# A change to a kernel

A Trainium2 kernel in Tile. Each change is traced through the code before it is run; then its result is given, and at the end why.

## The inputs

From the reference program:

~~~python
D_MODEL = 1024
BATCH = 1
SEQ = 2048
DEPTH = 1
MIX_WIDTH = D_MODEL
GLA_WIDTH = MIX_WIDTH // 2
GLA_HEADS = 4
GLA_DV = GLA_WIDTH // GLA_HEADS
GLA_DK = GLA_DV // 2
GLA_KEY_WIDTH = GLA_HEADS * GLA_DK
GATE_RANK = 16
GATE_TAU = 16.0
CHUNK = 64
FNET_WIDTH = MIX_WIDTH - GLA_WIDTH
FNET_GROUPS = 4
FNET_GDIM = FNET_WIDTH // FNET_GROUPS
LN_EPS = 1e-5
RMS_EPS = 1e-6
DEEPNORM_ALPHA = (2.0 * DEPTH) ** 0.25
DEEPNORM_BETA = (8.0 * DEPTH) ** -0.25
_SPLITS = [GLA_KEY_WIDTH,
           GLA_KEY_WIDTH,
           GLA_WIDTH,
           GATE_RANK,
           GATE_RANK,
           GLA_WIDTH,
           FNET_WIDTH,
           FNET_WIDTH]
IN_WIDTH = sum(_SPLITS)
_OFFSETS = list(np.cumsum(_SPLITS)[:-1])
kernel_name = "hybrid_gla_fnet_deepnorm_encoder"
_drawn_inputs = setup_inputs
def setup_inputs(seed: int = 0) -> dict:
    key = jax.random.key(seed)
    ks = jax.random.split(key, 12)
    x = jax.random.normal(ks[0], (BATCH, SEQ, D_MODEL), jnp.float32)
    w_in = jax.random.normal(ks[1], (DEPTH, D_MODEL, IN_WIDTH), jnp.float32) * D_MODEL ** -0.5
    v0, v1 = 2 * GLA_KEY_WIDTH, 2 * GLA_KEY_WIDTH + GLA_WIDTH
    w_in = w_in.at[:, :, v0:v1].multiply(DEEPNORM_BETA)
    w_gate_up_fwd = jax.random.normal(ks[2], (DEPTH, GATE_RANK, GLA_KEY_WIDTH), jnp.float32) * GATE_RANK ** -0.5
    b_gate_fwd = jax.random.normal(ks[3], (DEPTH, GLA_KEY_WIDTH), jnp.float32) * 0.1
    w_gate_up_bwd = jax.random.normal(ks[4], (DEPTH, GATE_RANK, GLA_KEY_WIDTH), jnp.float32) * GATE_RANK ** -0.5
    b_gate_bwd = jax.random.normal(ks[5], (DEPTH, GLA_KEY_WIDTH), jnp.float32) * 0.1
    gla_norm_g = 1.0 + 0.02 * jax.random.normal(ks[6], (DEPTH, GLA_WIDTH), jnp.float32)
    w_fnet = jax.random.normal(ks[7], (DEPTH, FNET_GROUPS, FNET_GDIM, FNET_GDIM), jnp.float32) * FNET_GDIM ** -0.5
    w_out = jax.random.normal(ks[8], (DEPTH, MIX_WIDTH, D_MODEL), jnp.float32) * (MIX_WIDTH ** -0.5 * DEEPNORM_BETA)
    ln_g = 1.0 + 0.02 * jax.random.normal(ks[9], (DEPTH, D_MODEL), jnp.float32)
    ln_b = 0.02 * jax.random.normal(ks[10], (DEPTH, D_MODEL), jnp.float32)
    return {"x": x, "w_in": w_in, "w_gate_up_fwd": w_gate_up_fwd, "b_gate_fwd": b_gate_fwd,
            "w_gate_up_bwd": w_gate_up_bwd, "b_gate_bwd": b_gate_bwd, "gla_norm_g": gla_norm_g,
            "w_fnet": w_fnet, "w_out": w_out, "ln_g": ln_g, "ln_b": ln_b}
def setup_inputs(seed=0):
    import zlib
    import numpy as np
    out = dict(_drawn_inputs(seed))
    spreads = {}
    factors = {'w_gate_up_fwd': 4.062,
     'b_gate_fwd': 8.0,
     'w_gate_up_bwd': 3.977,
     'b_gate_bwd': 8.0,
     'gla_norm_g': 8.0,
     'ln_g': 2.85,
     'ln_b': 2.921}
    for name, (base, spread) in spreads.items():
        noise = np.random.default_rng([zlib.crc32(name.encode()), seed]).standard_normal(out[name].shape)
        drawn = base * np.exp(spread * noise) if base else spread * noise
        out[name] = __import__('jax').numpy.asarray(drawn.astype(out[name].dtype))
    for name, factor in factors.items():
        out[name] = (out[name] * factor).astype(out[name].dtype)
    return out
~~~

## The kernel

This version passes the check below. Parts that the changes do not touch are left out, as marked.

~~~python
import math
from contextlib import ExitStack
import numpy as np
import concourse.bass as bass
import concourse.tile as tile
from concourse import mybir
F32 = mybir.dt.float32
F32R = mybir.dt.float32r
BF16 = mybir.dt.bfloat16
U8 = mybir.dt.uint8
I32 = mybir.dt.int32
AF = mybir.ActivationFunctionType
ALU = mybir.AluOpType
PSUM = bass.MemoryType.PSUM
DRAM = bass.MemoryType.DRAM
P = 128
SEQ = 2048
DM = 1024
KB = DM // P
BLK = 256
NBLK = SEQ // BLK
NCH = SEQ // P
H = 4
TAU = 16.0
ALPHA = 2.0 ** 0.25
LN_EPS = 1e-5
RMS_EPS64 = 64e-6
MID = 63
WARM = 11
LIMIT = 28.0
NS = 6
LAST = ((0, 1), (0, 2), (0, 6), (0, 5), (0, 3), (1, 1), (1, 6), (0, 7), (1, 7), (0, 4), (1, 4), (1, 5), (1, 3), (1, 2))
CAP = (LIMIT + 1.0) * TAU
def f32(ap):
    return ap.bitcast(F32)
class Kern:
    def __init__(self, tc, ctx, a):
        self.tc, self.nc, self.ctx, self.a = tc, tc.nc, ctx, a
    def pool(self, name, bufs=1, space=None, ctx=None):
        kw = {} if space is None else {"space": space}
        return (ctx or self.ctx).enter_context(self.tc.tile_pool(name=name, bufs=bufs, **kw))
    def split(self, hi, lo, src, lo_eng=None, hi_eng=None):
        nc = self.nc
        if hi_eng is None:
            nc.scalar.copy(out=hi, in_=src)
        else:
            hi_eng.tensor_copy(out=hi, in_=src)
        (lo_eng or nc.vector).tensor_tensor(out=lo, in0=src, in1=f32(hi), op=ALU.subtract)
    def load_w(self, tag, src, nkb, cols, eng=None):
        nc = self.nc
        w = self.wpool.tile([P, 2, nkb, cols], F32R, name=tag + "_w", tag=tag)
        for k in range(nkb):
            for c in range(0, cols, 512):
                cs = slice(c, c + 512)
                raw = self.xpool.tile([P, 512], F32, name="wraw", tag="wraw", bufs=4)
                nc.sync.dma_start(out=raw, in_=src[:, k, cs])
                self.split(w[:, 0, k, cs], w[:, 1, k, cs], raw, eng, eng)
        return w
    def load_x(self, b, lo_eng=None):
        nc = self.nc
        halves = []
        for hf in range(2):
            raw = self.xpool.tile([P, 4, BLK], F32, name="xraw", tag="xraw", bufs=2)
            self.x_dma = nc.sync.dma_start(out=raw, in_=self.a["xt"][b, :, 4 * hf:4 * hf + 4, :])
            t = self.xpool.tile([P, 2, 4, BLK], F32R, name="xhl", tag="xhl", bufs=4)
            self.split(t[:, 0], t[:, 1], raw, lo_eng)
            halves.append(t)
        return halves
    def proj_t(self, ps, xh, w, c0):
        for k in range(KB):
            x = xh[k // 4]
            for i, (s, m) in enumerate(((0, 0), (0, 1), (1, 0))):
                mm = self.nc.tensor.matmul(ps, w[:, s, k, c0:c0 + P], x[:, m, k % 4, :],
                                           start=(k == 0 and i == 0), stop=(k == KB - 1 and i == 2))
        return mm
    def proj_n(self, ps, xh, w, t, c0, cols, ks=range(KB)):
        for k in ks:
            x = xh[k // 4]
            for i, (s, m) in enumerate(((0, 0), (0, 1), (1, 0))):
                self.nc.tensor.matmul(ps, x[:, s, k % 4, t * P:(t + 1) * P], w[:, m, k, c0:c0 + cols],
                                      start=(k == 0 and i == 0), stop=(k == KB - 1 and i == 2))
    def ps(self, tag, shape, bufs):
        return self.psum.tile(shape, F32, name=tag, tag=tag, bufs=bufs)
    def mm(self, shape):
        return self.ps("mm", shape, 4)
    def pa(self, shape):
        return self.ps("pa", shape, 2)
    def pg(self, shape):
        return self.ps("pg", shape, 2)
    def run(self):
# ... lines 91 to 95 left out
        self.u_d = d.tile([P, NCH, 512], F32, name="u_d")
        self.zf_d = [d.tile([P, 4, BLK], F32, name=f"zf_d{b}") for b in range(NBLK)]
        self.zg_d = [d.tile([P, 4, BLK], F32, name=f"zg_d{b}") for b in range(NBLK)]
        self.mf_d = d.tile([P, 4, SEQ], F32, name="mf_d")
        self.q_d = [d.tile([P, 4, BLK], F32, name=f"q_d{b}") for b in range(NBLK)]
        self.qr_d = [d.tile([P, 2, BLK], F32, name=f"qr_d{b}") for b in range(NBLK)]
        self.kr_d = [d.tile([P, 2, BLK], F32, name=f"kr_d{b}") for b in range(NBLK)]
        self.oi_d = [d.tile([P, 2, 512], F32, name=f"oi_d{b}") for b in range(NBLK)]
# ... lines 104 to 112 left out
    def open_main(self, ctx):
        self.mctx = ctx
        self.wpool = self.pool("wts", ctx=ctx)
        self.xpool = self.pool("xs", ctx=ctx)
    def phase1(self):
        nc, a = self.nc, self.a
        V, G = nc.vector, nc.gpsimd
        ADD, SUB = ALU.add, ALU.subtract
        with ExitStack() as ctx:
            wt = {}
            big = [self.wpool.tile([P, 4, 2, 4, BLK], F32R, name=t + "_s", tag=t) for t in ("wC", "wB")]
# ... lines 124 to 126 left out
            for j, c in enumerate((1, 2)):
                wt[1, c] = [self.fpool.tile([P, 4, BLK], F32R, name="w4", tag=f"h{2 * j + i}") for i in range(2)]
            src = (a["w_u"], a["w_zf"])
            def w_split(u, c, raw):
                self.split(wt[u, c][0], wt[u, c][1], raw)
            ts = [[self.fpool.tile([P, 2, BLK], F32, name="ws", tag=f"t{2 - 2 * u + h}") for h in range(2)]
                  + [self.xpool.tile([P, 2, BLK], F32, name="ws", tag="wraw", bufs=4) for h in range(2)] for u in range(2)]
            def w_half(u, c, o):
                for h in range(2):
                    ks = slice(2 * h, 2 * h + 2)
                    self.split(wt[u, c][0][:, ks], wt[u, c][1][:, ks], ts[u][2 * o + h])
            def w_prep(rp):
                RW = {}
                def load(u, qs):
                    for q in qs:
                        RW[u, q] = rp.tile([P, 4, BLK], F32, name="raww", tag="raww", bufs=6)
                        nc.sync.dma_start(out=RW[u, q], in_=src[u][:, q // 2 * 4:q // 2 * 4 + 4, q % 2 * BLK:(q % 2 + 1) * BLK])
                load(0, (0, 2, 1, 3))
                load(1, (0, 2))
                for u in range(2):
                    T = ts[u]
                    r = lambda q, h: RW[u, q][:, 2 * h:2 * h + 2]
                    def sub(o, x, y):
                        V.tensor_tensor(out=o, in0=x, in1=y, op=SUB)
# ... lines 151 to 170 left out
            def w_late():
                t = self.wpool.tile([P, 4, 2, 4, BLK], F32R, name="wA_s", tag="wA")
                for j, c in enumerate(((0, 7), (1, 7), (0, 4), (1, 4))):
                    wt[c] = [t[:, j, i] for i in range(2)]
                for c, o in ((7, 0), (4, 1)):
                    for u in (1, 0):
                        w_half(u, c, o)
            self.gn = self.const.tile([P, 4], F32, name="gn")
            def zg_first(rp):
                w = self.wzg = self.wpool.tile([P, 2, KB, 512], F32R, name="wA_w", tag="wA")
                xh = [[self.xpool.tile([P, 2, 4, BLK], F32R, name="xhl", tag="xhl", bufs=4) for _ in range(2)] for _ in range(2)]
                ps = {}
                def load(dst, src, hi, lo):
                    nc.sync.dma_start(out=dst, in_=src)
                    self.split(hi, lo, dst)
                def raw():
                    return rp.tile([P, 4, BLK], F32, name="raww", tag="raww", bufs=6)
                def mms(bs, cs, ks):
                    for k in ks:
                        for b in bs:
                            for c in cs:
                                if k == 0:
                                    ps[b, c] = self.pa([P, BLK]) if b and c > 1 else self.mm([P, BLK])
                                for i, (s, m) in enumerate(((0, 0), (0, 1), (1, 0))):
                                    nc.tensor.matmul(ps[b, c], w[:, s, k, c * P:(c + 1) * P], xh[b][k // 4][:, m, k % 4],
                                                     start=(k == 0 and i == 0), stop=(k == KB - 1 and i == 2))
                for hf in range(2):
                    xr = self.xpool.tile([P, 4, BLK], F32, name="xraw", tag="xraw", bufs=2)
# ... lines 199 to 221 left out
            def zg_out(b, c, ps, zp):
                zs = zp.tile([P, BLK], F32, name="zs", tag=f"t{c}")
                nc.scalar.activation(out=zs, in_=ps, func=AF.Silu)
                nc.scalar.activation(out=zs, in_=zs, func=AF.Copy, scale=self.gn[:, c:c + 1])
                nc.sync.dma_start(out=self.zg_d[b][:, c], in_=zs)
            def zg_block(b, xh, bg, zp):
                for c in range(4):
                    ps = self.mm([P, BLK])
                    self.proj_t(ps, xh, self.wzg, c * P)
                    zg_out(b, c, ps, zp)
                    next(bg, None)
# ... lines 233 to 248 left out
            def slot(dt=F32R):
                i = cnt[0] % NS
                cnt[0] += 1
                return (self.xpool if i < 4 else st).tile([P, 2, 4, BLK], dt, name="x", tag="xhl" if i < 4 else "xh2",
                                                          bufs=4 if i < 4 else NS - 4)
            def quad_x(p, q):
                return a["xt"][2 * p + q // 2][:, q % 2 * 4:q % 2 * 4 + 4]
            def x_raw(p, q, load=True):
                i = cnt[1] % 4
                cnt[1] += 1
                t = (self.xpool if i < 2 else st).tile([P, 4, BLK], F32, name="xraw", tag="xraw", bufs=2)
                if load:
                    nc.sync.dma_start(out=t, in_=quad_x(p, q))
                return t
            def x_split(x, c, raw):
                if c not in x:
                    x[c] = slot()
                self.split(x[c][:, 0], x[c][:, 1], raw)
            def x_sum(o, i, j, op=SUB):
                V.tensor_tensor(out=o, in0=i, in1=j, op=op)
# ... lines 269 to 282 left out
            def x_prep(p, x):
                a11 = x_raw(p, 0)
                x_split(x, 1, a11)
                yield
                a12 = x_raw(p, 1)
                x_split(x, 2, a12)
                yield
                yield from x_rest(x, a11, a12, x_raw(p, 2), x_raw(p, 3))
            ORDER = (6, 5, 3, 7, 4)
            def product(u, c, x):
                ps = self.mm([P, 2, BLK])
                w, xc = wt[u, c], [x[c][:, i] for i in range(2)]
                s_, m_ = (xc, w) if u == 0 else (w, xc)
                for i in range(2):
                    for k in range(4):
                        for j, (s, m) in enumerate(((0, 0), (0, 1), (1, 0))):
                            nc.tensor.matmul(ps[:, i], s_[s][:, k, i * P:(i + 1) * P], m_[m][:, k],
                                             start=(k == 0 and j == 0), stop=(k == 3 and j == 2))
                return ps
            acc = {}
            def tmp(p, u, n):
                acc[p, u, n] = (st if u else self.fpool).tile([P, 2, BLK], F32, name=f"t{u}{n}", tag=f"t{n}")
            def store(u, n, p, i, j):
                t = acc.pop((p, u, n))
                if u:
                    self.last_silu = nc.scalar.activation(out=t, in_=t, func=AF.Silu)
                    nc.sync.dma_start(out=self.zf_d[2 * p + i][:, 2 * j:2 * j + 2], in_=t)
                else:
                    nc.sync.dma_start(out=self.u_d[:, 4 * p + 2 * i:4 * p + 2 * i + 2, j * BLK:(j + 1) * BLK], in_=t)
            def run(u, c, p, x):
                ps = product(u, c, x)
                T = lambda n: acc[p, u, n]
# ... lines 315 to 363 left out
            NP = NBLK // 2
# ... lines 365 to 369 left out
            for p in range(NP):
# ... lines 371 to 376 left out
                for n, (u, c, _) in enumerate(seq):
# ... lines 378 to 382 left out
                    if p == NP - 1 and (u, c) == (1, 4):
                        self.fw = self.wpool.tile([P, 56, P], F32, name="fw", tag="wA")
# ... lines 385 to 389 left out
    def fft_load(self, g):
        u = self.fw[:, 16 * (g % 2):16 * (g % 2) + 16]
        n = 4 if g == 0 else NCH
        for b in range(0, NCH, n):
            self.nc.sync.dma_start(out=u[:, b:b + n], in_=self.u_d[:, b:b + n, g * P:(g + 1) * P])
    def consts(self):
        nc, a = self.nc, self.a
        ident = self.ident = self.const.tile([P, P], F32, name="ident")
        nc.sync.dma_start(out=ident, in_=a["ident"])
        mf = self.mf = self.const.tile([P, P], F32, name="mf")
        nc.sync.dma_start(out=mf, in_=a["maskf"])
        mb = self.mb = self.const.tile([P, 512], U8, name="mb")
# ... lines 402 to 404 left out
        wgr = self.xpool.tile([97, 512], F32, name="wgr", tag="wraw", bufs=4)
        wg = self.wg = self.const.tile([98, 512], F32R, name="wg")
        wgl = self.xpool.tile([97, 512], F32R, name="wgl", tag="wraw", bufs=4)
# ... lines 408 to 411 left out
        wlo_d = self.dram.tile([1, 512], F32, name="wlo_d")
        nc.sync.dma_start(out=wlo_d, in_=f32(wgl[96:97]))
        nc.sync.dma_start(out=f32(wg[97:98]), in_=wlo_d)
    def phase2(self):
        nc, a = self.nc, self.a
        with ExitStack() as ctx:
            fp = self.pool("p2", ctx=ctx)
            yps = [self.pool("p2y" + i, ctx=ctx) for i in "01"]
            cw = self.xpool.tile([P, 768], F32, name="cw", tag="xraw", bufs=2)
# ... lines 421 to 423 left out
            wcs = [[self.fpool.tile([P, 512], F32R, name="wcs", tag=f"t{2 * i + j}") for j in range(2)] for i in range(2)]
# ... lines 425 to 429 left out
            def fft(g, out):
                V = nc.vector
# ... lines 432 to 442 left out
                tn = math.tan(math.pi / 8)
                def stt(out, x, s, y, op=ALU.add):
                    V.scalar_tensor_tensor(out=out, in0=x, scalar=float(s), in1=y, op0=ALU.mult, op1=op)
                def tt(out, x, y, op):
                    V.tensor_tensor(out=out, in0=x, in1=y, op=op)
                ADD, SUB = ALU.add, ALU.subtract
                e, o = eo[:, 0:8], eo[:, 8:16]
                F, D = tm[:, 0:4], tm[:, 4:8]
                tt(F, e[:, 0:4], e[:, 4:8], ADD)
                tt(D, e[:, 0:4], e[:, 4:8], SUB)
                BR = lambda k: bb[:, k]
                BI = lambda k: bb[:, 8 + k]
# ... lines 455 to 466 left out
                A = tm[:, 0:3]
                B = tm[:, 3:6]
# ... lines 469 to 490 left out
                for i, (lo, st) in enumerate(((1, 1), (3, 1), (5, 1), (0, 7))):
                    t = self.fpool.tile([P, 2, 4, P], F32R, name="bhl", tag=f"h{i}")
# ... lines 493 to 502 left out
            et = self.wpool.tile([P, 2, 9, 384], F32R, name="et", tag="wB")
            def et_load(ks):
                for k in ks:
                    raw = self.xpool.tile([P, 384], F32, name="eraw", tag="wraw", bufs=4)
                    nc.sync.dma_start(out=raw, in_=a["etab"][:, k])
                    self.split(et[:, 0, k], et[:, 1, k], raw)
                    yield
            def prelude():
                yield from fft(0, bt0)
                yield from et_load((1, 2, 3, 4, 5))
                yield next(nf1)
                yield from et_load((6, 7, 0, 8))
                yield next(nf1)
                yield next(nf1)
            def qk_block(b, xh):
                for c0, d in ((256, self.kr_d[b]), (0, self.qr_d[b])):
                    ps = self.mm([P, 2, BLK])
                    for i in range(2):
                        self.qk_mm = self.proj_t(ps[:, i], xh, self.wqk, c0 + i * P)
                        if i == 0:
                            yield
                    qe = yps[1].tile([P, 2, BLK], F32, name="qe", tag="qe", bufs=2)
                    self.last_ev = nc.scalar.copy(out=qe, in_=ps)
                    nc.scalar.dma_start(out=d, in_=qe)
                    yield
            def stage2(g, bt, ks):
                yhl = fp.tile([P, 2, 2, 256], F32R, name="yhl", tag="yhl", bufs=2)
# ... lines 530 to 546 left out
            def mixdown(g, ks, yhl, yv):
# ... lines 548 to 564 left out
                qs = fp.tile([P, 2, P], F32, name="qs", tag="qs")
# ... lines 566 to 570 left out
            def gate_f(g, yf):
                for b in range(NBLK):
                    zf = yps[1].tile([P, BLK], F32, name="zfl", tag="zfl", bufs=4)
                    nc.sync.dma_start(out=zf, in_=self.zf_d[b][:, g, :])
                    yb = yf[:, b * BLK:(b + 1) * BLK]
                    (nc.gpsimd if g < 3 else nc.vector).tensor_tensor(out=yb, in0=yb, in1=zf, op=ALU.mult)
                    if b % 2:
                        bs = slice((b - 1) * BLK, (b + 1) * BLK)
                        nc.sync.dma_start(out=self.mf_d[:, g, bs], in_=yf[:, bs])
            def fnet_pe():
# ... lines 581 to 586 left out
                for _ in pre:
                    pass
                pend = None
                for g in range(4):
                    nb = [] if g else nb1
                    nf = nf1 if g == 0 else fft(g + 1, nb) if g < 3 else iter(())
                    yf = yps[g % 2].tile([P, SEQ], F32, name="yf", tag="yf")
                    yv = yf.rearrange("p (k r) -> p r k", r=16)
                    for ks in ((1, 2), (3, 4), (5, 6), (7,), (0, 8)):
                        with self.tc.issue_after(self.qk_mm.ins):
                            yhl = stage2(g, bt, ks)
                        next(nf, None)
                        yield
                        if pend:
                            pend()
                        pend = lambda a=(g, ks, yhl, yv): mixdown(*a)
                        if ks[0] == 0:
                            pend = lambda a=(g, ks, yhl, yv), yf=yf: (mixdown(*a), gate_f(a[0], yf))
                        next(nf, None)
                        yield
                    for _ in nf:
# ... lines 608 to 611 left out
            def qk_all():
                xn = self.x0
                for b in range(NBLK):
                    xh = xn
                    if b + 1 < NBLK:
                        xn = self.load_x(b + 1)
                    yield from qk_block(b, xh)
            ga, gb = qk_all(), fnet_pe()
            def wvg_load():
                w = self.wvg = self.wpool.tile([P, 2, KB, 544], F32R, name="wA_w", tag="wA")
                raws = []
                for k in range(KB + 4):
                    if 0 < k <= KB:
                        raw = self.xpool.tile([P, 512], F32, name="wraw", tag="wraw", bufs=4)
                        nc.sync.dma_start(out=raw, in_=a["w_vg"][:, k - 1, 0:512])
                        raws.append((raw, w[:, 0, k - 1, 0:512], w[:, 1, k - 1, 0:512]))
                    elif k == 0:
                        raw = self.xpool.tile([P, KB, 32], F32, name="wraw", tag="wraw", bufs=4)
# ... lines 630 to 632 left out
                    if k >= 3:
                        raw, hi, lo = raws[k - 3]
                        with self.tc.issue_after(self.last_ev.ins):
                            nc.scalar.copy(out=hi, in_=raw)
                        nc.vector.tensor_tensor(out=lo, in0=raw, in1=f32(hi), op=ALU.subtract)
            gw = wvg_load()
            la, lb, step = True, True, 0
            while la or lb:
# ... lines 641 to 643 left out
                if la:
                    la = next(ga, 0) is None
                for _ in range(1 if step <= WARM else 2 if step < 27 else 3):
                    if lb:
                        lb = next(gb, 0) is None
                step += 1
            for _ in gw:
                pass
    def phase3(self):
        nc, a = self.nc, self.a
        V = nc.vector
        S = self.wpool.tile([P, NCH, 512], F32, name="S", tag="wC")
# ... lines 656 to 658 left out
        cmid = self.const.tile([P, NCH, 4], F32, name="cmid")
        cend = self.const.tile([P, NCH, 4], F32, name="cend")
        cst = self.const.tile([P, NCH, 4], F32, name="cst")
        alpha = self.const.tile([P, NCH, 4], F32, name="alpha")
        self.cend, self.cst, self.alpha = cend, cst, alpha
        ident, mf, mb, wg = self.ident, self.mf, self.mb, self.wg
        with self.tc.issue_after(self.last_silu.ins):
            self.preload = nc.scalar.preload_act_table_set("natural_log_exp_and_others")
        self.px = self.pool("px", ctx=self.mctx)
        wvg = self.wvg
        with ExitStack() as ctx:
            ga = self.pool("p3a", ctx=ctx)
            gp = self.pool("p3", ctx=ctx)
            rst = ga.tile([P, 2, 512], U8, name="rst")
# ... lines 673 to 676 left out
            one = ga.tile([P, 1], F32, name="one")
            nc.gpsimd.memset(one, 1.0)
            def gate_evac(pg_, t, rn):
                sl = pg_[:, 240:272]
                nc.scalar.copy(out=rn[:, t, 0:32].bitcast(F32R), in_=sl)
                self.rn_ev = nc.scalar.copy(out=rn[:, t, 64:96].bitcast(F32R), in_=sl)
                V.tensor_tensor(out=rn[:, t, 32:64].bitcast(F32R), in0=sl, in1=rn[:, t, 0:32], op=ALU.subtract)
            state = {}
            def pw_part(xh, t, blk, ks=range(KB)):
                if ks[0] == 0:
                    blk["pw"] = self.mm([P, 272])
                pw = blk["pw"]
                self.proj_n(pw, xh, wvg, t, 272, 272, ks)
                if ks[-1] < KB - 1:
                    return
                v = ga.tile([P, 512], F32, name="v", tag="v", bufs=5)
                blk["v"].append(v)
                gate_evac(pw, t, blk["rn"])
                nc.scalar.copy(out=v[:, 272:512], in_=pw[:, 0:240])
            def pv_part(xh, t, blk, pv=None, ks=range(KB)):
                if pv is None:
                    pv = self.mm([P, 272])
                self.proj_n(pv, xh, wvg, t, 0, 272, ks)
                if ks[-1] == KB - 1:
                    nc.scalar.copy(out=blk["v"][t][:, 0:272], in_=pv)
                return pv
            def gate_t(blk):
                rn = blk["rn"]
                tp = self.mm([P, 2, P])
                R = blk["R"] = ga.tile([98, BLK], F32R, name="R", tag="R", bufs=1)
                nc.vector.memset(f32(R[96:98]), 1.0)
                for t in range(2):
                    nc.tensor.transpose(tp[0:96, t], rn[:, t], ident)
                return nc.scalar.copy(out=R[0:96], in_=tp[0:96].rearrange("p t j -> p (t j)"))
            def gates(b, blk):
                R = blk["R"]
                pool = gp if b % 2 else ga
                g = pool.tile([P, 4, BLK], F32, name="g", tag="g")
                for i in range(2):
                    z = self.mm([P, 2, BLK])
                    for h in range(2):
                        hh = 2 * i + h
                        nc.tensor.matmul(z[:, h], wg[:, hh * P:(hh + 1) * P], R, start=True, stop=True)
                    gi = g[:, 2 * i:2 * i + 2]
                    nc.scalar.activation(out=gi, in_=z, func=AF.Abs)
                    with self.tc.issue_after(self.preload.ins):
                        nc.scalar.activation(out=gi, in_=gi, func=AF.Exp, scale=-1.0)
                    nc.scalar.activation(out=gi, in_=gi, func=AF.Ln, bias=one, scale=1.0)
                    V.scalar_tensor_tensor(out=gi, in0=z, scalar=0.0, in1=gi, op0=ALU.min, op1=ALU.subtract)
                c = pool.tile([P, 4, BLK], F32, name="c", tag="c")
                g2 = g.rearrange("p h t -> p (h t)")
                c2 = c.rearrange("p h t -> p (h t)")
                r2 = rst.rearrange("p t s -> p (t s)")
                V.tensor_tensor_scan(out=c2[0:64], data0=r2[0:64], data1=g2[0:64], initial=0.0,
                                     op0=ALU.mult, op1=ALU.add)
                blk["scan"] = c2, r2, g2
                c8 = c.rearrange("p h (t j) -> p (h t) j", j=P)
                g8 = g.rearrange("p h (t j) -> p (h t) j", j=P)
                blk["gc"] = g, c, g8, c8
            def gates1(blk):
                c2, r2, g2 = blk["scan"]
                V.tensor_tensor_scan(out=c2[64:128, ::-1], data0=r2[64:128, ::-1], data1=g2[64:128, ::-1], initial=0.0,
                                     op0=ALU.mult, op1=ALU.add)
            def gates2(b, blk):
                g, c, g8, c8 = blk["gc"]
                cv = c.rearrange("p h (t j) -> p t h j", j=P)
                cs_ = slice(2 * b, 2 * b + 2)
                nc.scalar.copy(out=cmid[:, cs_], in_=cv[:, :, :, MID])
                for o, f, r in ((cend, P - 1, 0), (cst, 0, P - 1)):
                    nc.scalar.copy(out=o[0:64, cs_], in_=cv[0:64, :, :, f])
                    nc.scalar.copy(out=o[64:128, cs_], in_=cv[64:128, :, :, r])
                V.tensor_tensor(out=g8, in0=c8, in1=c8[:, :, MID:MID + 1].broadcast_to([P, 8, P]), op=ALU.subtract)
                V.tensor_scalar(out=g8, in0=g8, scalar1=-CAP, scalar2=CAP, op0=ALU.max, op1=ALU.min)
                eq = c
                nc.scalar.activation(out=eq, in_=g, func=AF.Exp, scale=1.0 / TAU)
                nc.scalar.activation(out=g, in_=g, func=AF.Exp, scale=-1.0 / TAU)
                blk["eq"], blk["ek"] = eq, g
                scaled(blk)
                alphas(b)
                if b < NBLK - 1:
                    nc.sync.dma_start(out=self.q_d[b], in_=blk["q"])
            def qk_load(b, blk):
                blk["q"] = self.px.tile([P, 4, BLK], F32, name="qp", tag="qp", bufs=2)
                blk["kr"] = gp.tile([P, 4, BLK], F32, name="kr", tag="kr")
                for o, d in ((blk["q"], self.qr_d[b]), (blk["kr"], self.kr_d[b])):
                    for dr in range(2):
                        nc.sync.dma_start(out=o[64 * dr:64 * dr + 64].rearrange("d (i p) t -> d i p t", p=2),
                                          in_=d.rearrange("(p d) i t -> d i p t", p=2))
            def scaled(blk):
                V.tensor_tensor(out=blk["q"], in0=blk["q"], in1=blk["eq"], op=ALU.mult)
                V.tensor_tensor(out=blk["ek"], in0=blk["kr"], in1=blk["ek"], op=ALU.mult)
                blk["k"] = blk["ek"]
            def gla_a(b, t, blk):
                q, k = blk["q"], blk["k"]
                ts_ = slice(t * P, (t + 1) * P)
                af = self.pa([P, 4, P])
                ab = self.pa([P, 4, P])
                for h in range(4):
                    nc.tensor.matmul(af[:, h], k[0:64, h, ts_], q[0:64, h, ts_], start=True, stop=True)
                    nc.tensor.matmul(ab[:, h], k[64:128, h, ts_], q[64:128, h, ts_], start=True, stop=True)
                kt = self.pg([P, 4, P])
                for h in range(4):
                    nc.tensor.transpose(kt[:, h], k[:, h, ts_], ident)
                at = gp.tile([P, 4, P], F32, name="at", tag="at", bufs=2)
                V.tensor_tensor(out=at, in0=af, in1=mf.rearrange("p (o i) -> p o i", o=1).broadcast_to([P, 4, P]), op=ALU.mult)
                self.at_cp = V.copy_predicated(at.rearrange("p h i -> p (h i)"), mb, ab.rearrange("p h i -> p (h i)"))
                ks = gp.tile([P, 4, P], F32, name="ks", tag="ks", bufs=2)
                nc.scalar.copy(out=ks, in_=kt)
                blk["ak"].append((at, ks))
            def gla_b(b, t, blk):
                n = 2 * b + t
                (at, ks), v = blk["ak"][t], blk["v"][t]
                if t == 0:
                    blk["oi"] = self.px.tile([P, 2, 512], F32, name="oi", tag="oi", bufs=2)
                up = self.pg([P, 512])
                for h in range(4):
                    nc.tensor.matmul(up[:, h * P:(h + 1) * P], ks[:, h], v[:, h * P:(h + 1) * P], start=True, stop=True)
                if n + 1 < NCH:
                    nc.scalar.copy(out=S[0:64, n + 1], in_=up[0:64])
                if n > 0:
                    nc.scalar.copy(out=S[64:128, n - 1], in_=up[64:128])
                op = self.pg([P, 512])
                for h in range(4):
                    nc.tensor.matmul(op[:, h * P:(h + 1) * P], v[:, h * P:(h + 1) * P], at[:, h], start=True, stop=True)
                nc.scalar.copy(out=blk["oi"][:, t], in_=op)
                if t == 1 and b < NBLK - 1:
                    nc.sync.dma_start(out=self.oi_d[b], in_=blk["oi"])
            def alphas(b):
                n0, n1 = 2 * b, 2 * b + 1
                lo = max(n0 - 1, 0)
                for o in (cend, cst):
                    V.tensor_tensor(out=o[:, n0:n0 + 2], in0=o[:, n0:n0 + 2], in1=cmid[:, n0:n0 + 2], op=ALU.subtract)
                tf = gp.tile([P, 2, 4], F32, name="tf", tag="tf", bufs=2)
                m = n1 - lo
                V.tensor_tensor(out=tf[0:64, 0:m], in0=cend[0:64, lo:n1], in1=cmid[0:64, lo + 1:n1 + 1], op=ALU.add)
                V.tensor_tensor(out=tf[64:128, 0:m], in0=cend[64:128, lo + 1:n1 + 1], in1=cmid[64:128, lo:n1], op=ALU.add)
                nc.scalar.activation(out=alpha[0:64, lo:n1], in_=tf[0:64, 0:m], func=AF.Exp, scale=1.0 / TAU)
                nc.scalar.activation(out=alpha[64:128, lo + 1:n1 + 1], in_=tf[64:128, 0:m], func=AF.Exp, scale=1.0 / TAU)
            wof = self.wof_load()
            prev, old, xn = None, None, self.load_x(0)
            for b in range(NBLK):
                xh = xn
                blk = {"v": [], "ak": [], "rn": ga.tile([P, 2, 96], F32, name="rn", tag="rn")}
                pw_part(xh, 0, blk)
                if b > 1:
                    gla_b(b - 2, 0 if b == 2 else 1, old)
                pw_part(xh, 1, blk, range(4))
                if b == 2:
                    gla_a(0, 1, old)
                pw_part(xh, 1, blk, range(4, KB))
                if b > 1:
                    gates2(b - 1, prev)
                if b == 2:
                    gla_b(0, 1, old)
                if b > 1:
                    self.chain_f(2 * b - 3, 2 * b - 1)
                qk_load(b, blk)
                if b + 1 < NBLK:
                    with self.tc.issue_after(self.rn_ev.ins):
                        xn = self.load_x(b + 1)
                if 1 < b < 6:
                    with self.tc.issue_after(self.x_dma.ins):
                        next(wof)
                if b > 2:
                    gla_a(b - 1, 0, prev)
                if b == 0:
                    pv = pv_part(xh, 0, blk, None, range(4))
                R_ev = gate_t(blk)
                if b:
                    pv = pv_part(xh, 0, blk, None, range(4))
                else:
                    pv_part(xh, 0, blk, pv, range(4, KB))
                gates(b, blk)
                if b:
                    pv_part(xh, 0, blk, pv, range(4, KB))
                if b > 2:
                    gla_b(b - 1, 0, prev)
                if b == 2:
                    gla_a(1, 0, prev)
                pv = pv_part(xh, 1, blk, None, range(4))
                if b == 1:
                    with self.tc.issue_after(R_ev.ins):
                        gates2(0, prev)
                if b == 2:
                    gla_b(1, 0, prev)
                if b > 1:
                    gla_a(b - 1, 1, prev)
                    with self.tc.issue_after(self.at_cp.ins):
                        gates1(blk)
                else:
                    gates1(blk)
                pv_part(xh, 1, blk, pv, range(4, KB))
                if b == 1:
                    gla_a(0, 0, prev)
                old, prev = prev, blk
            b = NBLK
            gates2(b - 1, prev)
            gla_b(b - 2, 1, old)
            self.chain_f(2 * b - 3, 2 * b - 1)
            self.p4_start(prev)
            h15, h14 = self.head[NCH - 1], self.head[NCH - 2]
            self.outp(h15, [4, 5, 6, 7])
            gla_a(b - 1, 0, prev)
            self.outp(h14, [4, 5, 6, 7], (0,))
            gla_b(b - 1, 0, prev)
            self.chain_f(2 * b - 1, 2 * b)
            gla_a(b - 1, 1, prev)
            gla_b(b - 1, 1, prev)
            self.find_range(gp)
    def find_range(self, gp):
        V, nc = self.nc.vector, self.nc
        fl = gp.tile([P, NCH * 4], F32, name="fl")
        V.scalar_tensor_tensor(out=fl, in0=self.cend.rearrange("p n h -> p (n h)"), scalar=-1.0,
                               in1=self.cst.rearrange("p n h -> p (n h)"), op0=ALU.mult, op1=ALU.max)
        fm = gp.tile([P, 2], F32, name="fm")
        V.tensor_reduce(out=fm[:, 0:1], in_=fl, axis=mybir.AxisListType.X, op=ALU.max)
        V.tensor_scalar(out=fm[:, 1:2], in0=fm[:, 0:1], scalar1=LIMIT * TAU, scalar2=None, op0=ALU.is_gt)
        fs = self.pg([1, 1])
        one = gp.tile([P, 1], F32, name="fone")
        V.memset(one, 1.0)
        nc.tensor.matmul(fs, fm[:, 1:2], one, start=True, stop=True)
        self.flag = self.const.tile([1, 1], I32, name="flag")
        V.tensor_copy(out=self.flag, in_=fs)
    def p4_start(self, last=None):
        a = self.a
        self.blks = {}
        if last:
            self.blks[NBLK - 1] = last
        else:
            for _ in self.wof_load():
                pass
        self.p4_load(NBLK - 1)
        self.head = {n: self.p4_head(n) for n in (NCH - 1, NCH - 2)}
        self.wog = self.load_w("wA", a["w_out"][:, 0:4], 4, 1024)
    def wof_load(self):
        nc = self.nc
        w = self.wof = self.wpool.tile([P, 2, 4, 1024], F32R, name="wB_w", tag="wB")
        for k in range(4):
            for c in range(0, 1024, 512):
                raw = self.xpool.tile([P, 512], F32, name="wraw", tag="wraw", bufs=4)
                nc.sync.dma_start(out=raw, in_=self.a["w_out"][:, 4 + k, c:c + 512])
                self.split(w[:, 0, k, c:c + 512], w[:, 1, k, c:c + 512], raw)
            yield
    def p4_load(self, b):
        nc = self.nc
        d = self.blks.setdefault(b, {})
        mf = d["mf"] = self.xpool.tile([P, 4, BLK], F32, name="mf4", tag="xraw", bufs=2)
        nc.sync.dma_start(out=mf, in_=self.mf_d[:, :, b * BLK:(b + 1) * BLK])
        if "q" not in d:
            d["q"] = self.px.tile([P, 4, BLK], F32, name="qp4", tag="qp", bufs=2)
            nc.sync.dma_start(out=d["q"], in_=self.q_d[b])
            d["oi"] = self.px.tile([P, 2, 512], F32, name="oi4", tag="oi", bufs=2)
            nc.sync.dma_start(out=d["oi"], in_=self.oi_d[b])
    def general(self):
        reg = self.nc.values_load(self.flag[0:1, 0:1], min_val=0, max_val=P)
        with self.tc.If(reg > 0):
            with ExitStack() as ctx:
                gp = self.pool("gen", ctx=ctx)
                for h in range(H):
                    self.general_head(gp, h)
            with ExitStack() as ctx:
                self.open_main(ctx)
                self.px = self.pool("px0", ctx=ctx)
                self.S = self.wpool.tile([P, NCH, 512], F32, name="S0", tag="wC")
# ... lines 941 to 945 left out
    def general_head(self, gp, h):
        nc, a = self.nc, self.a
        V = nc.vector
        wq = gp.tile([P, KB, 2, 64], F32, name="gwq", tag="gwq")
        wk = gp.tile([P, KB, 2, 64], F32, name="gwk", tag="gwk")
        wv = gp.tile([P, KB, P], F32, name="gwv", tag="gwv")
        wl = gp.tile([P, KB, 32], F32, name="gwl", tag="gwl")
        wz = gp.tile([33, P], F32, name="gwz", tag="gwz")
# ... lines 954 to 960 left out
        one = gp.tile([P, 1], F32, name="gone", tag="gone")
        V.memset(one, 1.0)
        q, k, v, al = [gp.tile([P, SEQ], F32, name=f"g{c}", tag=f"g{c}") for c in "qkva"]
        lr = gp.tile([33, BLK], F32, name="glr", tag="glr")
        V.memset(lr[32:33], 1.0)
        for b in range(NBLK):
            bs = slice(b * BLK, (b + 1) * BLK)
            x = gp.tile([P, KB, BLK], F32, name="gx", tag="gx", bufs=2)
# ... lines 969 to 980 left out
            g = gp.tile([P, BLK], F32, name="gg", tag="gg")
            nc.scalar.activation(out=g, in_=z, func=AF.Abs)
            nc.scalar.activation(out=g, in_=g, func=AF.Exp, scale=-1.0)
            nc.scalar.activation(out=g, in_=g, func=AF.Ln, bias=one, scale=1.0)
            V.scalar_tensor_tensor(out=g, in0=z, scalar=0.0, in1=g, op0=ALU.min, op1=ALU.subtract)
            nc.scalar.activation(out=al[:, bs], in_=g, func=AF.Exp, scale=1.0 / TAU)
        vd = self.dram.tile([P, SEQ], F32, name=f"vd{h}")
        od = self.dram.tile([P, SEQ], F32, name=f"od{h}")
        nc.sync.dma_start(out=vd, in_=v)
        with self.tc.For_i(0, P, 1) as i:
            s = gp.tile([P, SEQ], F32, name="gs", tag="gs")
            st = gp.tile([P, SEQ], F32, name="gst", tag="gst")
            row = gp.tile([1, SEQ], F32, name="grow", tag="grow")
            nc.sync.dma_start(out=s, in_=vd[bass.ds(i, 1), :].broadcast_to([P, SEQ]))
            V.tensor_tensor(out=s, in0=s, in1=k, op=ALU.mult)
            V.tensor_tensor_scan(out=st[0:64], data0=al[0:64], data1=s[0:64], initial=0.0, op0=ALU.mult, op1=ALU.add)
            V.tensor_tensor_scan(out=st[64:128, ::-1], data0=al[64:128, ::-1], data1=s[64:128, ::-1], initial=0.0,
                                 op0=ALU.mult, op1=ALU.add)
            V.tensor_tensor(out=st, in0=st, in1=q, op=ALU.mult)
            for c in range(4):
                cs = slice(c * 512, (c + 1) * 512)
# ... lines 1002 to 1005 left out
        o = gp.tile([P, SEQ], F32, name="go", tag="gs")
# ... lines 1007 to 1009 left out
    def chain_step(self, dst, src, n, dr):
        ds = slice(64 * dr, 64 * dr + 64)
        S = self.S
        E = self.nc.gpsimd
        E.tensor_tensor(out=S[ds, dst], in0=S[ds, dst], in1=S[ds, src], op=ALU.add)
        d3 = S[ds, dst].rearrange("p (h v) -> p h v", h=4)
        al = self.alpha[ds, n].rearrange("p (h o) -> p h o", o=1).broadcast_to([64, 4, P])
        E.tensor_tensor(out=d3, in0=d3, in1=al, op=ALU.mult)
    def chain_f(self, n0, n1):
        for n in range(max(n0 - 1, 0), min(n1 - 1, NCH - 1)):
            if n + 1 < NCH:
                self.chain_step(n + 1, n, n, 0)
    def p4_head(self, n):
        t = n % 2
        mix = self.xpool.tile([P, 2, 8, P], F32R, name="mix", tag="xhl", bufs=4)
        self.split(mix[:, 0, 4:8], mix[:, 1, 4:8], self.blks[n // 2]["mf"][:, :, t * P:(t + 1) * P])
        return {"mix": mix}
    def outp(self, c, ebs, halves=(0, 1), cuts=((0, 512), (512, 512))):
        nc = self.nc
        w = self.wof if ebs[0] >= 4 else self.wog
        if ebs[0] >= 4:
            c.setdefault("y", []).extend((self.mm([P, cuts[i][1]]), *cuts[i]) for i in halves)
        for y, lo, m in c["y"][halves[0]:halves[-1] + 1]:
            for eb in ebs:
                for i, (s, v) in enumerate(((0, 0), (0, 1), (1, 0))):
                    nc.tensor.matmul(y, c["mix"][:, s, eb], w[:, v, eb % 4, lo:lo + m],
                                     start=(eb == 4 and i == 0), stop=(eb == 3 and i == 2))
    def phase4(self):
        nc, a = self.nc, self.a
        V = nc.vector
        with ExitStack() as ctx:
            p4 = self.pool("p4", ctx=ctx)
            lng = p4.tile([P, DM], F32, name="lng")
            lnb = p4.tile([P, DM], F32, name="lnb")
            nc.sync.dma_start(out=lng, in_=a["ln_g"].broadcast_to([P, DM]))
            nc.sync.dma_start(out=lnb, in_=a["ln_b"].broadcast_to([P, DM]))
            ones = p4.tile([P, P], F32R, name="ones")
            nc.vector.memset(f32(ones), 1.0 / P)
            e1 = p4.tile([P, 2], F32, name="e1")
# ... lines 1049 to 1051 left out
            def prep(n):
# ... lines 1053 to 1057 left out
                if "zg" not in d:
                    d["zg"] = p4.tile([P, 4, BLK], F32, name="zg4", tag="zg4", bufs=1)
# ... lines 1060 to 1062 left out
                xr = p4.tile([P, DM], F32, name="xr", tag="xr", bufs=2)
# ... lines 1064 to 1073 left out
                o = p4.tile([P, 512], F32, name="o4", tag="o4", bufs=2)
                V.tensor_tensor(out=o, in0=ip, in1=oi, op=ALU.add)
                sq = p4.tile([P, 512], F32, name="sq", tag="sq", bufs=2)
                nc.scalar.activation(out=sq, in_=o, func=AF.Square)
                shl = p4.tile([P, 2, 512], F32R, name="shl", tag="shl", bufs=1)
# ... lines 1079 to 1081 left out
            def norm(c):
                ms = self.pg([P, 512])
                nc.tensor.matmul(ms, ones, c["shl"][:, 0], start=True, stop=False)
                nc.tensor.matmul(ms, ones, c["shl"][:, 1], start=False, stop=True)
                rs, o, zg, mix = c["sq"], c["o"], c["zg"], c["mix"]
                nc.scalar.activation(out=rs, in_=ms, func=AF.Ln, bias=e1[:, 0:1], scale=1.0)
                self.rs = nc.scalar.activation(out=rs, in_=rs, func=AF.Exp, scale=-0.5)
                V.tensor_tensor(out=o, in0=o, in1=rs, op=ALU.mult)
                o3 = o.rearrange("p (h j) -> p h j", h=4)
                zgm[c["n"]] = (V if c["n"] == NCH - 1 else nc.gpsimd).tensor_tensor(out=zg, in0=o3, in1=zg, op=ALU.mult)
                self.split(mix[:, 0, 0:4], mix[:, 1, 0:4], zg)
            def finish(n, c):
                xr = c["xr"]
                r = p4.tile([P, DM], F32, name="r", tag="r", bufs=2)
                st = p4.tile([P, 4, 6], F32, name="st", tag="st", bufs=2)
# ... lines 1097 to 1102 left out
                mv = p4.tile([P, 4], F32, name="mv", tag="mv", bufs=2)
# ... lines 1104 to 1172 left out
def kernel(**inputs):
# ... lines 1174 to 1177 left out
    for name, arr in _layout(inputs).items():
        key = f"in_{name}_dram"
        arrays[key] = arr
        aps[name] = nc.dram_tensor(key, arr.shape, mybir.dt.from_np(arr.dtype), kind="ExternalInput").ap()
    aps["out"] = nc.dram_tensor("out_0_dram", (SEQ, DM), F32, kind="ExternalOutput").ap()
# ... lines 1183 to 1188 left out
~~~

## The check

Each version is built for the chip and then run in the instruction-level simulator with its race detector on. The run must end, and the outputs must be finite and agree with the reference within bounds. A version can fail by a data race, a semaphore race, a deadlock, NaN or inf, wrong values, a read of memory that it has not written, or a refusal by the build. The simulator fills memory that was never written with NaN and refuses most reads of bytes that still belong to an earlier tile. Tile gives a tile its slot at its first write; tiles of one tag take their slots in the order in which the code first writes them, while other ready work may be reordered; a deadlock over slots is found when the kernel is built. The race detector takes semaphore waits and drains, with what follows from them, as order. Queue order serves between TensorE's matmuls and transposes, except in the row-tile case below; on another engine it does not order a compute instruction's write after an earlier compute instruction's read, whatever the distance. It also counts as data races, when nothing orders them, two engines on one PSUM bank and 32-partition quadrant, reads included; two matmuls from different row tiles of one tiling mode into one bank and quadrant; and two Pool instructions in which different Q7 cores both read or both write the same 16 partitions, the cores being counted from each operand's start partition. A wait on an engine's compute instruction covers its earlier compute instructions. Most reads of SBUF or PSUM bytes last written under another tensor's name are refused, padding included.

## Change 1, to the kernel above

~~~diff
--- before.py
+++ after.py
@@ -729,14 +729,11 @@
                 r2 = rst.rearrange("p t s -> p (t s)")
                 V.tensor_tensor_scan(out=c2[0:64], data0=r2[0:64], data1=g2[0:64], initial=0.0,
                                      op0=ALU.mult, op1=ALU.add)
-                blk["scan"] = c2, r2, g2
+                V.tensor_tensor_scan(out=c2[64:128, ::-1], data0=r2[64:128, ::-1], data1=g2[64:128, ::-1], initial=0.0,
+                                     op0=ALU.mult, op1=ALU.add)
                 c8 = c.rearrange("p h (t j) -> p (h t) j", j=P)
                 g8 = g.rearrange("p h (t j) -> p (h t) j", j=P)
                 blk["gc"] = g, c, g8, c8
-            def gates1(blk):
-                c2, r2, g2 = blk["scan"]
-                V.tensor_tensor_scan(out=c2[64:128, ::-1], data0=r2[64:128, ::-1], data1=g2[64:128, ::-1], initial=0.0,
-                                     op0=ALU.mult, op1=ALU.add)
             def gates2(b, blk):
                 g, c, g8, c8 = blk["gc"]
                 cv = c.rearrange("p h (t j) -> p t h j", j=P)
@@ -779,7 +776,7 @@
                     nc.tensor.transpose(kt[:, h], k[:, h, ts_], ident)
                 at = gp.tile([P, 4, P], F32, name="at", tag="at", bufs=2)
                 V.tensor_tensor(out=at, in0=af, in1=mf.rearrange("p (o i) -> p o i", o=1).broadcast_to([P, 4, P]), op=ALU.mult)
-                self.at_cp = V.copy_predicated(at.rearrange("p h i -> p (h i)"), mb, ab.rearrange("p h i -> p (h i)"))
+                V.copy_predicated(at.rearrange("p h i -> p (h i)"), mb, ab.rearrange("p h i -> p (h i)"))
                 ks = gp.tile([P, 4, P], F32, name="ks", tag="ks", bufs=2)
                 nc.scalar.copy(out=ks, in_=kt)
                 blk["ak"].append((at, ks))
@@ -826,8 +823,6 @@
                 pw_part(xh, 1, blk, range(4, KB))
                 if b > 1:
                     gates2(b - 1, prev)
-                if b == 2:
-                    gla_b(0, 1, old)
                 if b > 1:
                     self.chain_f(2 * b - 3, 2 * b - 1)
                 qk_load(b, blk)
@@ -837,37 +832,23 @@
                 if 1 < b < 6:
                     with self.tc.issue_after(self.x_dma.ins):
                         next(wof)
-                if b > 2:
+                pv = pv_part(xh, 0, blk, None, range(4))
+                R_ev = gate_t(blk)
+                pv_part(xh, 0, blk, pv, range(4, KB))
+                if b == 2:
+                    gla_b(0, 1, old)
+                gates(b, blk)
+                if b > 1:
                     gla_a(b - 1, 0, prev)
-                if b == 0:
-                    pv = pv_part(xh, 0, blk, None, range(4))
-                R_ev = gate_t(blk)
-                if b:
-                    pv = pv_part(xh, 0, blk, None, range(4))
-                else:
-                    pv_part(xh, 0, blk, pv, range(4, KB))
-                gates(b, blk)
-                if b:
-                    pv_part(xh, 0, blk, pv, range(4, KB))
-                if b > 2:
-                    gla_b(b - 1, 0, prev)
-                if b == 2:
-                    gla_a(1, 0, prev)
-                pv = pv_part(xh, 1, blk, None, range(4))
+                pv = pv_part(xh, 1, blk, None, range(5))
                 if b == 1:
                     with self.tc.issue_after(R_ev.ins):
                         gates2(0, prev)
-                if b == 2:
-                    gla_b(1, 0, prev)
-                if b > 1:
-                    gla_a(b - 1, 1, prev)
-                    with self.tc.issue_after(self.at_cp.ins):
-                        gates1(blk)
-                else:
-                    gates1(blk)
-                pv_part(xh, 1, blk, pv, range(4, KB))
-                if b == 1:
-                    gla_a(0, 0, prev)
+                elif b > 1:
+                    gla_b(b - 1, 0, prev)
+                pv_part(xh, 1, blk, pv, range(5, KB))
+                if b:
+                    gla_a(b - 1, min(b - 1, 1), prev)
                 old, prev = prev, blk
             b = NBLK
             gates2(b - 1, prev)
~~~

### Trace

1. The diff, hunk by hunk.
- `gates`: the reversed scan over `c2[64:128]` moves in from `gates1`, which is deleted along with `blk["scan"]`. Tags `g`, `c`; tile `rst`.
- `gla_a`: the `self.at_cp` binding is dropped; the instruction stays.
- Loop, first part: `if b == 2: gla_b(0, 1, old)` no longer stands between `gates2(b - 1, prev)` and `self.chain_f(2 * b - 3, 2 * b - 1)`. Tags `pg`, `v`, `at`, `ks`, `oi`; tile `S`.
- Loop, second part: `pv_part(xh, 0, ...)` is finished before `gates`. `gla_b(0, 1, old)` reappears just before `gates(b, blk)`. The two `gla_a` calls, `gla_b(b - 1, 0, prev)` and the 4/4 cut of `pv_part(xh, 1, ...)` (now 5/3) are rearranged. Tags `mm`, `pa`, `pg`, `at`, `ks`.

2. The scan. Is `c` fully written before its readers? `gates` allocates `c`, scans `c2[0:64]`, then at once `c2[64:128, ::-1]`, with the same data and operands as before. `gates2` is its first reader, and it comes later for every block (at b = 1 for block 0, in the next trip or, for the last block, after the loop otherwise). The two scans are neighbours on VectorE on disjoint partitions, and neither reads the other's output. Each instruction's own inputs start in one quadrant, 0 or 64. This closes.

3. Names. Does anything printed still use `gates1`, `blk["scan"]` or `self.at_cp`? The only printed uses were lines that the diff removes. `R_ev` is still bound on each trip, before `with self.tc.issue_after(R_ev.ins)`. `pv` is bound from `pv_part(xh, 0, blk, None, range(4))`, and the next `pv_part` line passes it on. For the second half, `range(5)` then `range(5, KB)` covers k = 0..7 once, with start at k = 0 and stop at k = 7.

4. PSUM tag `mm`, four slots. A trip takes, in order: pw0, pw1, pv0, tp, z0, z1, pv1. pv0 stays open across `gate_t`'s tp, two live slots. z0 needs the slot of pw0 or an equivalent, evacuated by `gate_evac` and `nc.scalar.copy(out=v[:, 272:512], ...)`, all traced earlier. pv1's slot was last tp's or pv0's, whose copies are traced earlier. No cycle shows up.

5. Tags `pa` and `pg`, two slots each. Every `gla_a` takes two `pa` tiles and one `pg`, all consumed inside the call. `gla_b` takes `up` and `op`, both copied out inside. At b = 2 the sequence is gla_b(0,0), gla_a(0,1), gla_b(0,1), gla_a(1,0), gla_b(1,0), gla_a(1,1). Each call's readers come before the next taker, so it closes.

6. Tags `at`/`ks` (two slots) and `v` (five). At b = 2: gla_a(0,0), from b = 1, holds the first; gla_a(0,1) the second; gla_a(1,0) the third, reusing what gla_b(0,0) released; gla_a(1,1) the fourth, reusing what gla_b(0,1) released. For `v`: pw0(2) is the fifth tile. pw1(2) is the sixth and needs block 0's t = 0, whose reader gla_b(0,0) is traced before it. At b = 3 the seventh needs block 0's t = 1, read by gla_b(0,1) in trip 2. Fine.

7. Tags `g`, `c`, `qp`, `kr`. gates(2) uses pool `ga` and replaces block 0's `g`, which is `blk["k"]` for block 0; the last reader is gla_a(0,1), earlier in the trip. gates(3) replaces block 1's `g` in `gp`; the last reader is gla_a(1,1), at the end of trip 2. The third `qp` at qk_load(2) replaces block 0's q, also last read by gla_a(0,1). At b = 1, `qk_load(1)` stands before `gates2(0, prev)`, which reads the single `kr` slot; that order is not altered, and nothing in `gates2(0)` depends on block 1's `kr` load. The `issue_after` there only orders ACT's instructions behind `R_ev`, an earlier ACT copy.

8. The forward chain at b = 2. Which `S` entries does it use, and who writes them? `self.chain_f(2 * b - 3, 2 * b - 1)` is chain_f(1, 3). The loop `range(max(n0 - 1, 0), min(n1 - 1, NCH - 1))` is range(0, 2), so n = 0 and n = 1.
- n = 0: `chain_step(1, 0, 0, 0)` reads `S[0:64, 1]` and `S[0:64, 0]`.
- n = 1: `chain_step(2, 1, 1, 0)` runs `E.tensor_tensor(out=S[ds, dst], in0=S[ds, dst], in1=S[ds, src], op=ALU.add)` with dst = 2, so it reads `S[0:64, 2]`.
The writer is `nc.scalar.copy(out=S[0:64, n + 1], in_=up[0:64])` in `gla_b`, with n = 2*b + t. Entry 1 comes from gla_b(0, 0), run at the head of trip 2: good. Entry 2 comes from n = 1, which is gla_b(0, 1).

9. Where is gla_b(0, 1) now? Before, it stood directly ahead of `chain_f`. Now it comes after `pv_part(xh, 0, blk, pv, range(4, KB))`, well after `chain_f(1, 3)`. No earlier call has t = 1 for block 0: trip 2's opening call takes `0 if b == 2 else 1`, that is t = 0. So `chain_step(2, 1, 1, 0)` reads `S[0:64, 2]` before its writer is traced. Tile follows program order for dependences: the later ACT copy becomes a write after a read and is made to wait for the Pool instructions. No schedule puts it first.

10. What lies in `S[0:64, 2]` at that moment? `S` is `self.wpool.tile([P, NCH, 512], F32, name="S", tag="wC")`, 32 KiB per partition. The `wC` slot earlier held `wC_s`, of [P, 4, 2, 4, BLK], also 32 KiB, so those bytes belong to an earlier tile under another name. Lines 656 to 658 are left out. The chain needs `S[0:64, 0]` to be given a start there, and whether more is filled cannot be seen. If entry 2 was not filled, the Pool read is of another tile's bytes. If all of `S` was zeroed, the read is legal, but gla_b(0, 1) then overwrites `S[0:64, 2]` with only its own update, losing the carried state from entry 1, and every later forward entry is wrong.

11. The other trips. At b = 3, chain_f(3, 5) steps into entries 3 and 4. Entry 3 is from gla_b(1, 0) in trip 2; entry 4 from gla_b(1, 1) at the head of trip 3. At b = 7, chain_f(11, 13) steps into 11 and 12: gla_b(5, 0) in trip 6, gla_b(5, 1) at the head of trip 7. Those are in order. For `alpha`, the n = 1 step needs `alpha[0:64, 1]`, written by alphas(1) inside gates2(1, prev) just before, so only `S` is early.

12. Weighing. Tags, PSUM banks, scans and names hold. The fault is the moved gla_b(0, 1, old): trip 2's forward chain consumes `S[0:64, 2]` before any printed writer, certain on every schedule. The simulator refuses most reads of bytes that still belong to an earlier tile, so the forecast is that the run stops on that Pool add. Wrong values are the alternative only if the unseen lines fill entry 2 of `S`.

Verdict before the run: it reads memory that it has not written, or goes out of bounds (chance of passing: 3 in 100).

### Result

The version read memory that it had not written, or went out of bounds.

~~~text
RuntimeError: Attempt to read data for sbuf tensor S_4839 (id: 352) accessed memory that's potentially conflicting with
  - wC_w_2717 (line 51, 
~~~

## Trying a fix

Steps 8 and 9 found it: `S_4839` is `S`, read at `S[0:64, 2]` by `chain_f(1, 3)`. The other owner is `wC_w_2717`, a `load_w` tile of tag `wC` named at line 51, rather than step 10's `wC_s`. The message is cut after that.

~~~diff
--- before.py
+++ after.py
@@ -824,6 +824,4 @@
                 if b > 1:
                     gates2(b - 1, prev)
-                if b > 1:
-                    self.chain_f(2 * b - 3, 2 * b - 1)
                 qk_load(b, blk)
                 if b + 1 < NBLK:
@@ -838,4 +836,6 @@
                 if b == 2:
                     gla_b(0, 1, old)
+                if b > 1:
+                    self.chain_f(2 * b - 3, 2 * b - 1)
                 gates(b, blk)
                 if b > 1:
~~~

At b = 2 the chain now follows both writers, `gla_b(0, 0)` and `gla_b(0, 1)`, and the change's own lines stay. On later trips nothing between the old and new places touches `S` or `alpha`, and the chain takes no tile slot. Rings `mm`, `pg`, `at`, `ks` and `v` still find their readers traced first. The remaining risk is a second fault in the rearranged order that the refused read hid. Chance of passing: 90 in 100.

The patched version passed the check.

The run confirms that `chain_f` placed after `gla_b(0, 1, old)` closes the refused read; the patched version was not run on a chip. This cures the fault and keeps every other line of the change. It gives up the chain's earlier place ahead of `qk_load` on all trips from b = 2, although the trips from b = 3 already had their writers in order. The run does not single out which Pool instruction was refused.

## Why change 1 failed

The check refuses most reads of bytes that still belong to an earlier tile, this Pool add's among them, and Tile takes dependences from traced order. Before the change, `gla_b(0, 1, old)` stood directly ahead of the chain, so the copy into entry 2 was the earlier access and the Pool add waited for it.

A chip has no such refusal. By the code it would add leftover data, and the later copy would then overwrite entry 2 without the carried state, so a chip is harmed too (not run).

The trace in hindsight. The forecast of a refused read was right. Steps 8 and 9 decided it, and they hold.

Step 10's `wC_s` did hold the slot at one time, but it is not the tile in the message.

The result narrows the doubt about lines 656 to 658: they do not fill all of `S`. Steps 4 to 7 were not contradicted; the patched version keeps those orders. Step 10 left the start value of entry 0 to left-out lines.

To carry over. When a call that writes a state entry is moved past a chain that accumulates over entries, list the indices the chain reads on that trip and find the traced writer of each. Check specially the trips with their own branch, such as `b == 2` here.
